# A change to a kernel

A Trainium2 kernel in raw Bass. Each change is traced through the code before it is run; then its result is given, and at the end why.

## The inputs

From the reference program:

~~~python
D_MODEL = 1024
BATCH = 1
SEQ = 512
DEPTH = 1
DEC_BATCH = 8
DEC_SEQ = 1
PAST_LEN = 4096
PAGE_SIZE = 128
W_SCONV = D_MODEL
K_SCONV = 3
W_CCONV = D_MODEL
K_CCONV = 31
D_IN_ALL = 3 * W_SCONV + 2 * W_CCONV + 2 * D_MODEL
N_EXPERTS = 64
TOP_K = 8
N_GROUPS = 8
TOPK_GROUPS = 4
D_EXPERT = D_MODEL // 4
D_SHARED = D_EXPERT
ROUTED_SCALE = 2.5
RMS_EPS = 1e-6
LN_EPS = 1e-5
kernel_name = "hybrid_gconv_conformer_moe_step"
_drawn_inputs = setup_inputs
def setup_inputs(seed: int = 0) -> dict:
    key = jax.random.key(seed)
    ks = list(jax.random.split(key, 40))
    nrm = lambda k, shape, s: jax.random.normal(k, shape, jnp.float32) * s
    L, D, E, F = DEPTH, D_MODEL, N_EXPERTS, D_EXPERT
    return {
        'x_prompt': nrm(ks[0], (BATCH, SEQ, D), 1.0),
        'x_sample': nrm(ks[1], (DEC_BATCH, DEC_SEQ, D), 1.0),
        'state_sconv': nrm(ks[2], (L, DEC_BATCH, K_SCONV - 1, W_SCONV), 1.0),
        'state_cconv': nrm(ks[3], (L, DEC_BATCH, K_CCONV - 1, W_CCONV), 0.5),
        'c_prompt': nrm(ks[4], (BATCH, D), 1.0),
        'c_sample': nrm(ks[5], (DEC_BATCH, D), 1.0),
        'w_ada': nrm(ks[6], (L, D, 6 * D), 0.5 * D ** -0.5),
        'b_ada': nrm(ks[7], (L, 6 * D), 0.02),
        'g_pre1': 1.0 + nrm(ks[8], (L, D), 0.02),
        'g_post1': 1.0 + nrm(ks[9], (L, D), 0.02),
        'g_pre2': 1.0 + nrm(ks[10], (L, D), 0.02),
        'g_post2': 1.0 + nrm(ks[11], (L, D), 0.02),
        'w_in': nrm(ks[12], (L, D, D_IN_ALL), D ** -0.5),
        'w_sconv': nrm(ks[13], (L, K_SCONV, W_SCONV), K_SCONV ** -0.5),
        'w_out_a': nrm(ks[14], (L, W_SCONV, D), W_SCONV ** -0.5),
        'w_cconv': nrm(ks[15], (L, K_CCONV, W_CCONV), K_CCONV ** -0.5),
        'b_cconv': nrm(ks[16], (L, W_CCONV), 0.02),
        'ln_g': 1.0 + nrm(ks[17], (L, W_CCONV), 0.02),
        'ln_b': nrm(ks[18], (L, W_CCONV), 0.02),
        'w_out_b': nrm(ks[19], (L, W_CCONV, D), W_CCONV ** -0.5),
        'b_out_b': nrm(ks[20], (L, D), 0.02),
        'w_o': nrm(ks[21], (L, D, D), D ** -0.5),
        'w_router': nrm(ks[22], (L, D, E), D ** -0.5),
        'e_bias': nrm(ks[23], (L, E), 0.01),
        'w1': nrm(ks[24], (L, E, D, F), D ** -0.5),
        'w3': nrm(ks[25], (L, E, D, F), D ** -0.5),
        'w2': nrm(ks[26], (L, E, F, D), F ** -0.5),
        'ws1': nrm(ks[27], (L, D, D_SHARED), D ** -0.5),
        'ws3': nrm(ks[28], (L, D, D_SHARED), D ** -0.5),
        'ws2': nrm(ks[29], (L, D_SHARED, D), D_SHARED ** -0.5),
    }
def setup_inputs(seed=0):
    import zlib
    import numpy as np
    out = dict(_drawn_inputs(seed))
    spreads = {}
    factors = {'g_post1': 3.122, 'g_post2': 8.0, 'ln_g': 5.758}
    for name, (base, spread) in spreads.items():
        noise = np.random.default_rng([zlib.crc32(name.encode()), seed]).standard_normal(out[name].shape)
        drawn = base * np.exp(spread * noise) if base else spread * noise
        out[name] = __import__('jax').numpy.asarray(drawn.astype(out[name].dtype))
    for name, factor in factors.items():
        out[name] = (out[name] * factor).astype(out[name].dtype)
    return out
~~~

## The kernel

This version passes the check below. Parts that the changes do not touch are left out, as marked.

~~~python
from contextlib import ExitStack
import concourse.bass as bass
from concourse import mybir
F32 = mybir.dt.float32
F32R = mybir.dt.float32r
F16 = mybir.dt.float16
I32 = mybir.dt.int32
U32 = mybir.dt.uint32
ALU = mybir.AluOpType
ACT = mybir.ActivationFunctionType
AX = mybir.AxisListType
ds = bass.ds
# ... lines 13 to 17 left out
def build_program(
    nc, x_prompt, x_sample, state_sconv, state_cconv, c_prompt, c_sample,
    w_ada, b_ada, g_pre1, g_post1, g_pre2, g_post2, w_in, w_sconv, w_out_a,
    w_cconv, b_cconv, ln_g, ln_b, w_out_b, b_out_b, w_o, w_router, e_bias,
    w1, w3, w2, ws1, ws3, ws2,
    y_prompt, y_sample, new_sconv_p, new_sconv_s, new_cconv_p, new_cconv_s,
):
# ... lines 25 to 27 left out
    T = NP + NS
    HT = T // 2
    C = D // P
    KS, KC = w_sconv.shape[1], w_cconv.shape[1]
    E, FE = w1.shape[1], w1.shape[3]
# ... lines 33 to 42 left out
    assert T % 2 == 0 and FT == 2 and C == 8 and LAST == NS and E == 64 and NP % P == 0
    h2_rows = nc.dram_tensor("h2_rows", (T, D), F32, kind="Internal").ap()
    y_rows = nc.dram_tensor("y_rows", (T * TOPK, D), F32, kind="Internal").ap()
    g2_rows = nc.dram_tensor("g2_rows", (NSEQ, D), F32, kind="Internal").ap()
    x1_dram = nc.dram_tensor("x1_dram", (T, D), F32, kind="Internal").ap()
    ctx = ExitStack()
    with ctx:
        def sb(name, shape, dt=F32):
            return ctx.enter_context(nc.sbuf_tensor(name, shape, dt))
        def sem(name):
            return ctx.enter_context(nc.semaphore(name))
        SLOT = 6144
        RING = 4
        R = C * T
        UNIT = C * P
        RAW0, SPLIT0, ROWS0 = 3 * R, 3 * R + 5 * UNIT, 3 * R + 9 * UNIT
        def parts(*sizes):
            with ExitStack() as inner:
                return [inner.enter_context(nc.sbuf_tensor(f"{n}", [P, size], dt)) for n, size, dt in sizes]
        DEEP = RING + 2
        w6 = parts(("w6", RING * SLOT + 2 * R + 2 * SLOT, F32))[0]
# ... lines 64 to 72 stand in the diff
        def tiles(t):
            return t[:, :].rearrange("p (c t) -> p c t", c=C)
        h_hi, h_lo, va_hi = (tiles(t) for t in s_areas[0:3])
# ... lines 76 to 82 stand in the diff
               for a in [RAW0 + n * UNIT for n in range(5)] + [RAW5, RAW5 + UNIT]]
        NU = 7
        tT = rflat[:, 2 * R:3 * R].rearrange("p (c t) -> p c t", c=C)
        late_w = rflat[:, 2 * R:2 * R + 4 * UNIT].rearrange("p (k n) -> p k n", k=C)
        ada_k = [rflat[:, a:a + 2 * UNIT] for a in [2 * k * UNIT for k in range(6)] + [SPLIT0 + 2 * UNIT, RAW5]]
        arow = rflat[:, ROWS0:ROWS0 + 512]
        assert RAW5 + 2 * UNIT <= RING * SLOT
        def region(n):
            return act5[:, n * R:(n + 1) * R].rearrange("p (c t) -> p c t", c=C)
        xT, hT, cv, va, mT = (region(n) for n in range(5))
        gb = hT
        x_tok = cv.rearrange("p c t -> p (c t)")[:, 0:4 * D].rearrange("p (i d) -> p i d", i=4)
        va_flat = act5[:, 3 * R:4 * R]
        x_stok = va_flat[0:NS, 0:D]
        c_tok = va_flat[0:NSEQ, D:2 * D]
        vrow = va_flat[:, 2 * D:2 * D + P]
        wcrow = va_flat[0:124, 2 * D + P:2 * D + 3 * P].rearrange("p (a c) -> p a c", a=2)
        sarow = va_flat[:, 2 * D + 3 * P:2 * D + 4 * P]
        p2row = va_flat[0:C, 2 * D + 4 * P:2 * D + 5 * P]
        assert 2 * D + 5 * P <= R
        sbrow = act5[0:120, 4 * R:4 * R + 2 * D].rearrange("p (a d) -> p a d", a=2)
        o = 2 * R + SLOT
        x1tok = act5[:, o:o + TT * D].rearrange("p (i d) -> p i d", i=TT)
        hx = ring[:, 0, 4 * D:6 * D].rearrange("p (b d) -> p b d", b=2)
        hflat = act5[:, R:2 * R]
        yb = hflat[:, 2 * D:4 * D].rearrange("p (b d) -> p b d", b=2)
        xflat = act5[:, 0:R]
# ... lines 110 to 118 left out
        assert o <= 2 * D
# ... lines 120 to 125 left out
        assert o <= R
        def slot_part(s_, a, n):
            if s_ < RING:
                return ring[:, s_, a:a + n]
            a += (s_ - RING) * SLOT + 2 * R
# ... lines 131 to 153 left out
        eactT = parts(("eactT", 256, F32))[0][:, :].rearrange("p (f s) -> p f s", f=2)
# ... lines 155 to 158 left out
        stB = act5[:, 4 * R + 2 * D:4 * R + 2 * D + C * NS * (KC - 1)].rearrange("p (c n) -> p c n", c=C)
        assert 2 * D + C * NS * (KC - 1) <= R
# ... lines 161 to 170 left out
        scr = sb("scr", [P, 4, T])
        ain, acs, abs_, vv = (scr[:, n, :] for n in range(4))
        rs = sb("rs", [P, T])
        tail = sb("tail", [P, C, 48])
        sflat = scr[:, :, :].rearrange("p n t -> p (n t)")
        one_of = act5[:, 2 * R + SLOT:2 * R + 2 * SLOT]
# ... lines 177 to 180 left out
        assert TT * (NA + NB) <= SLOT
# ... lines 182 to 197 left out
        scT = parts(("scT", C * P // CG, F32))[0][:, :].rearrange("p (c s) -> p c s", c=C)
# ... lines 199 to 223 left out
        out_done = sem("out_done")
# ... lines 225 to 229 left out
        w_raw = [sem(f"w_raw_{s}") for s in range(NU)]
        items_used = sem("items_used")
        dve_step = sem("dve_step")
        pool_step = sem("pool_step")
        names = ("w_hi w_lo ada_row arow_done ada_T h_dve va_hi_act va_lo_pool h_lo_dve cv_lo_dve m_lo_dve sg_done ain_done acs_done abs_done glu_done ada2_done u_done v_done va_done "
# ... lines 235 to 238 left out
                 "lt_act score0_dve score_s_act mask_dve rank_pe idx_dve table_dve late_chain t_dve "
                 "g_done m_done m_chain t_cp stat_mm sqd idx_ab idx_mm hx_T hx_done "
                 "m_hi_dve aff_act gp_pe gm_dve early_dve early_pe last_pass_dve x1t_T x1t_done x1t_dve h2_dve oneE_dve sh_mm sh_ev sh_act "
                 "idx_pe xe_dve ex1 ex3 ex_sil ex_mul exA ea_act "
                 "ex_y ex_yd gcopy scopy passed yb_free es_dve es_pe "
                 "yacc fin_sq root_act fin_out").split()
        S = {n: sem(n) for n in names}
        rows_out = [sem(f"rows_out{b}") for b in range(2)]
        xg_in = [sem(f"xg_in{b}") for b in range(2)]
        y_out = [sem(f"y_out{b}") for b in range(2)]
        y_first_in = sem("y_first_in")
        y_last_in = [sem(f"y_last_in{b}") for b in range(TT - 1)]
        order = tuple(range(TT))
        tile_out = [sem(f"tile_out{b}") for b in range(3)]
        g2_out, g2_in = sem("g2_out"), sem("g2_in")
        bank_of = (6, 0, 2, 4, 6)
        smp_in = sem("smp_in")
        LA = 7
        def flat(ap):
            return ap.rearrange("p c t -> p (c t)")
# ... lines 259 to 275 stand in the diff
        stat_no = {x: 2 + n for n, x in enumerate(stat_order)}
        square_no = {x: C + 1 + n for n, x in enumerate(square_order)}
        STATS = 1 + len(stat_order)
        root_no = {"A1": 1, "A2": 2, "B1": 3, "B2": 4}
        rs_no = {"A1": 3, "A2": 4, "B1": 5, "B2": 6}
        turn_no = {"A1": 1, "A2": C + 2, "B1": C + 3, "B2": 2 * C + 4}
        block = ctx.enter_context(nc.Block())
        @block.sync
        def _(sp):
            def w_src(t, col, n):
                return t[0, :, col:col + n].rearrange("(k p) n -> p k n", p=P)
            sp.dma_start(x_tok, x_prompt[0].rearrange("(i p) d -> p i d", p=P)).then_inc(x_in, 16)
            def passed():
                sp.sem_inc(S["passed"], 1)
            def input_weights(it, first=False):
                def ada_chunk(s):
                    chunk = it * 1024 + (s * 512 + 2 * D)
                    if not first:
                        chunk = sp.snap(chunk, min_val=2 * D, max_val=6 * D - 512)
                    sp.wait_ge(S["ada_row"], it * 2 + (s + 1))
# ... lines 296 to 298 left out
                for jj in range(2):
                    j = it * 2 + jj
                    for i, a in enumerate((4, 3, 0, 2, 1, 5, 6)):
                        if i == 5:
                            sp.wait_ge(S["ada_T"], 1)
                        sp.wait_ge(S["w_lo"], it * 14 + (NU * jj + i + 1))
                        passed()
                        sp.dma_start(raw[i], w_in[0, :, ds(j * P + a * D, P)].rearrange("(k p) n -> p k n", p=P)
                                     ).then_inc(w_raw[i], 16)
                        if first and jj == 0 and i == 0:
                            for k in range(C):
                                sp.dma_start(ada_k[k], w_ada[0, k * P:(k + 1) * P, 0:4 * 512]).then_inc(ada_in[k], 16)
                                if k == 3:
                                    st_rows = state_cconv.rearrange("l n k d -> (l n k) d").rearrange("(a r) d -> r a d", a=2)
                                    for r in (slice(0, 112), slice(112, 120)):
                                        sp.dma_start(sbrow[r], st_rows[r]).then_inc(st_in, 16)
                            sp.dma_start(ebias[:, :], e_bias.to_broadcast([P, E])).then_inc(late_in, 16)
                        if jj == 0 and i == 3:
                            ada_chunk(0)
                        if jj == 1 and i == 3:
                            ada_chunk(1)
            input_weights(0, True)
            with sp.Fori(1, C // 2) as it:
                input_weights(it)
            def up_weights(e, slot, both=((w1, 0), (w3, 1))):
                for w_, m in both:
                    sp.dma_start(w13[slot][:, m],
                                 w_[0, ds(e, 1), :, :].rearrange("a (p k) n -> p (a k n)", p=P)).then_inc(w_big[slot], 16)
# ... lines 327 to 349 stand in the diff
            up_weights(1, 2, ((w1, 0),))
            sp.wait_ge(rows_out[0], 16 * 3)
            sp.wait_ge(rows_out[1], 16 * 2)
            down_weights(5, 0)
            sp.wait_ge(S["idx_mm"], 1)
            up_weights(4, 5)
            down_weights(4, 5)
            sp.wait_ge(S["sh_mm"], 2 * FT)
            up_weights(5, 0)
            sp.wait_ge(S["table_dve"], 1)
            def refill(e, before, u):
                slot = (u + 1) % DEEP
                steps = sp.value_load(used_by[0:1, ds(before, 1)], min_val=1, max_val=STEPS)
                sp.wait_ge(S["ex3"], steps)
                passed()
                up_weights(e, slot)
                sp.wait_ge(S["ex_y"], steps + 1)
                passed()
                down_weights(e, slot)
            with sp.Fori(1, 4) as g:
# ... lines 370 to 432 left out
            sp.wait_ge(out_done, 16 * 6)
# ... lines 434 to 436 left out
        def _(pool):
# ... lines 438 to 445 left out
            pool.sem_inc(S["w_lo"], NU)
# ... lines 447 to 488 left out
            def split_lo(n, raw_slot, b):
                pool.wait_ge(S["w_hi"], n + 1)
                pool.tensor_tensor(wsplit[:, b, 1], raw[raw_slot], wsplit[:, b, 0], ALU.subtract).then_inc(S["w_lo"], 1)
# ... lines 492 to 502 left out
            with pool.Fori(0, C // 2) as it:
                for jj in range(2):
                    j = it * 2 + jj
                    for i in range(NU):
                        f = NU * jj + i
                        split_lo(it * 14 + (f + 2), (i + 2) % NU, f % 2)
                        if i == 3:
                            pool.wait_ge(S["acs_done"], j + 2)
                            pool.wait_ge(S["ain_done"], j + 2)
                            pool.wait_ge(S["v_done"], j + 1)
                            pool.tensor_tensor(up[:, KS - 1:], acs[:, 0:NP], ain[:, 0:NP], ALU.mult).then_inc(S["pool_chain"], 1)
                            pool.tensor_tensor(us[:, :, KS - 1], acs[:, NP:T], ain[:, NP:T], ALU.mult).then_inc(S["pool_chain"], 1)
                            pool.tensor_copy(us[:, :, 0:KS - 1],
                                             vecs[:, V_SA:V_SA + 128].rearrange("p (n k c) -> p n k c", n=NS, c=C)[:, :, :, ds(j, 1)]
                                             .rearrange("p n k c -> p n (k c)")).then_inc(S["pool_chain"], 1)
                            pool.wait_ge(S["pool_chain"], j * 4 + 3)
                            pool.tensor_copy(tail[:, ds(j, 1), 38:40].rearrange("p a n -> p (a n)"), up[:, NP:NP + 2]).then_inc(S["pool_chain"], 1)
                            pool.wait_ge(S["pool_chain"], j * 4 + 4)
                            pool.tensor_copy(tail[:, ds(j, 1), 40:48].rearrange("p a n -> p (a n)"), us[:, :, KS - 1]).then_inc(S["u_done"], 1)
                        if i == 5:
                            gated(j)
                        if jj == 1 and i in (2, 3, 4, 6):
                            with pool.If(it > C // 2 - 2):
                                for c in {2: (0, 1), 3: (2, 3), 4: (4, 5), 6: (6, 7)}[i]:
# ... lines 527 to 534 stand in the diff
                pool.wait_ge(S["sh_ev"], 2 * f + 2)
                pool.tensor_tensor(scr[:, 2 + f, :], sg[:, :], rs[:, :], ALU.mult).then_inc(S["sh_act"], 1)
            shared_gated(0)
            pool.wait_ge(rows_out[0], 16 * 3)
            pool.wait_ge(rows_out[1], 16 * 2)
            pool.wait_ge(S["idx_dve"], 2)
            pool.wait_ge(g2_out, 16)
            last_row, last_y = pool.alloc_register("last_row"), pool.alloc_register("last_y")
            pool.reg_mov(last_row, 4 * T - 1)
            pool.reg_mov(last_y, T * TOPK - 1)
            def wait_here():
                pool.sem_inc(S["passed"], 1)
            def gather(p, u):
                pool.tensor_copy(gidx[:, 4 * u:4 * u + 4], idxG[:, ds(p * 4, 4)]).then_inc(S["gcopy"], 1)
                pool.wait_ge(S["gcopy"], p + 1)
                wait_here()
                for g in range(4):
                    at = 4 * u + g
                    pool.indirect_dma_start(out=xgs[u][:, g * QR:(g + 1) * QR], out_offset=None,
                                            in_=h2_rows.rearrange("t (q d) -> (t q) d", q=4),
# ... lines 555 to 610 left out
        def _(act):
            def mark(ins, name):
                ins.then_inc(S[name], 1)
            def split_hi(raw_slot, b, loads):
                act.wait_ge(w_raw[raw_slot], loads)
                act.activation(wsplit[:, b, 0], raw[raw_slot], ACT.Copy).then_inc(S["w_hi"], 1)
# ... lines 617 to 637 left out
            mark(act.activation(xT[:, :, NP:T], ps[:, 5, 0:C * NS].rearrange("p (c s) -> p c s", c=C), ACT.Copy), "xs_act")
            act.wait_ge(S["cT_pe"], 1)
            act.wait_ge(consts, 12)
            mark(act.activation(scT[:, :, 0:NSEQ], ps[:, 4, 0:C * NSEQ].rearrange("p (c s) -> p c s", c=C), ACT.Copy), "cT_act")
            for c in range(C):
                act.wait_ge(S["xT_pe"], c + 1)
                mark(act.activation(xT[:, c, 0:NP], ps[:, c % 4, 0:NP], ACT.Copy), "xT_act")
# ... lines 645 to 649 left out
            mark(act.activation(rs[:, 0:3 * Q].rearrange("p (q n) -> p q n", q=3), ps[:, 1:4, 0:Q], ACT.Copy), "xrt_act")
            mark(act.activation(rs[:, 3 * Q:4 * Q], ps[:, 7, 0:Q], ACT.Copy), "xrt_act")
            W2 = NS * (KC - 1)
            for b in range(4):
                act.wait_ge(S["stB_pe"], b + 1)
                mark(act.activation(stB[:, 2 * b:2 * b + 2, :].rearrange("p c n -> p (c n)"), ps[:, 4 + b, 0:2 * W2],
                                    ACT.Copy), "stB_act")
            act.wait_ge(S["vecs_pe"], 1)
            mark(act.activation(vecs[:, 0:NV], ps[:, 1, 0:NV], ACT.Copy), "vecs_act")
            act.wait_ge(S["ada_row"], 1)
            mark(act.activation(arow, ps[:, 0, :], ACT.Copy), "arow_done")
            split_hi(1, 1, 16)
            for c in range(C):
# ... lines 663 to 668 left out
                mark(act.activation(h_hi[:, c, 0:NP], hT[:, c, 0:NP], ACT.Copy), "h_act")
            act.dma_start(new_cconv_s[0, :, 0:KC - 2, :], state_cconv[0, :, 1:KC - 1, :]).then_inc(out_done, 16)
            act.dma_start(new_sconv_s[0, :, 0:KS - 2, :], state_sconv[0, :, 1:KS - 1, :]).then_inc(out_done, 16)
            def va_split(c):
                act.wait_ge(S["va_done"], c + 2)
                act.activation(va_hi[:, c, :], va[:, c, :], ACT.Copy).then_inc(S["va_hi_act"], 1)
# ... lines 675 to 678 left out
            def ada_rows(row, before):
                act.wait_ge(S["ada_row"], row)
                act.wait_ge(S["ada_T"], before)
                act.activation(arow[:, 0:512], ps[:, 4, :], ACT.Copy).then_inc(S["arow_done"], 1)
            with act.Fori(0, C // 2) as it:
                for jj in range(2):
                    j = it * 2 + jj
                    for i in range(NU):
                        f = NU * jj + i
                        bank = 2 * (f % 2)
                        act.wait_ge(items_used, it * 14 + (f + 1))
                        split_hi((i + 2) % NU, f % 2, it * 32 + 16 * (jj + (i + 2) // NU + 1))
# ... lines 691 to 693 left out
                        elif i == 2:
                            act.wait_ge(S["u_done"], j + 1)
                            taken(lambda a, b: ain[:, a:b], ACT.Copy, bank, "ain_done")
                            act.wait_ge(S["glu_done"], j + 2)
                            act.activation(tail[:, ds(j, 1), 0:KC - 1].rearrange("p a n -> p (a n)"), glu[:, NP:NP + KC - 1], ACT.Copy)
                            act.activation(tail[:, ds(j, 1), KC - 1:KC - 1 + NS].rearrange("p a n -> p (a n)"),
                                           glus[:, :, KC - 1], ACT.Copy)
                        elif i == 3:
                            taken(lambda a, b: acs[:, a:b], ACT.Copy, bank, "acs_done")
                        elif i == 4:
                            act.wait_ge(S["va_done"], j + 1)
                            taken(lambda a, b: abs_[:, a:b], ACT.Copy, bank, "abs_done")
                        elif i == 5:
                            taken(lambda a, b: mT[:, ds(j, 1), a:b].rearrange("p c t -> p (c t)"), ACT.Sigmoid, bank, "g_done")
                        elif i == 6:
# ... lines 709 to 719 left out
            def next_unit(n):
                k = n - 56 + 2
                act.wait_ge(items_used, n + 1)
                split_hi(k % 4, n % 2, 16 * (8 + k // 4 + 1))
            def square(c):
                if c >= 4:
                    act.wait_ge(S["cen_dve"], 2 + max(1, c - 4))
                act.activation(scr[:, c % 4, :], cv[:, c, :], ACT.Square).then_inc(S["sqd"], 1)
# ... lines 728 to 749 left out
            next_unit(60)
            for j in range(2, 5):
                silu(j)
            next_unit(61)
            for j in range(5, C):
                silu(j)
            act.wait_ge(S["tails_pe"], 1)
            mark(act.activation(tailrows[:, :], ps[0:48, 6:8, :].rearrange("p b n -> p (b n)"), ACT.Copy), "tailrows_act")
            act.wait_ge(S["tails_pe"], 2)
            mark(act.activation(grow, ps[0:NSEQ, 4:6, :].rearrange("p b n -> p (b n)"), ACT.Copy), "tailrows_act")
            act.dma_start(wr, w_router[0].rearrange("(k p) e -> p k e", p=P)).then_inc(late_in, 16)
            act.wait_ge(S["tailrows_act"], 2)
            act.dma_start(g2_rows, grow).then_inc(g2_out, 16)
            act.dma_start(new_cconv_p[0, 0], tailrows[0:KC - 1, :]).then_inc(out_done, 16)
            act.dma_start(new_cconv_s[0, :, KC - 2, :], tailrows[KC - 1:KC - 1 + NS, :]).then_inc(out_done, 16)
            act.dma_start(new_sconv_p[0, 0], tailrows[38:40, :]).then_inc(out_done, 16)
            act.dma_start(new_sconv_s[0, :, KS - 2, :], tailrows[40:48, :]).then_inc(out_done, 16)
            for n in range(62, 72):
                next_unit(n)
            def split_ahead(n):
# ... lines 770 to 776 stand in the diff
                s, c = x.split()
                c, (a, b) = int(c), part[s[0]]
                if s[1] == "2":
# ... lines 780 to 786 stand in the diff
                mark(act.activation(sg[:, 0:n], ps[:, stat_bank[s], 0:n], ACT.Sqrt, bias=eps[:, 0:1]), "root_act")
            def root_rows(s):
                n, (a, b) = quarter[s[0]], part[s[0]]
# ... lines 790 to 799 stand in the diff
                for x in squares_after[u]:
                    square_of(x)
                if u == 8:
# ... lines 803 to 811 stand in the diff
                act.activation(x1tok[:, i, :], ps[:, 1:3, :].rearrange("p b n -> p (b n)"), ACT.Copy).then_inc(S["x1t_done"], 1)
            def x1_out(i):
                act.wait_ge(S["x1t_done"], i + 1)
                act.dma_start(x1_dram[i * P:(i + 1) * P, :], x1tok[:, i, :]).then_inc(spill, 16)
            lt = scr[:, 0, :]
            def logits_rows(h):
                a, b = part[h]
                act.wait_ge(S["logits_pe"], "AB".index(h) + 1)
                mark(act.activation(lt[:, a:b], ps[:, 0, 0:wide[h]], ACT.Copy), "lt_act")
            root("B1")
            x1_rows(0)
            root_rows("B1")
            x1_out(0)
            for c in range(4):
                square_of(f"B2 {c}")
            x1_rows(1)
            for c in range(4, C):
                square_of(f"B2 {c}")
            root("B2")
            x1_out(1)
            logits_rows("A")
# ... lines 833 to 849 left out
            def h2_rows_out(i):
# ... lines 851 to 854 left out
                elif i == 4:
                    act.wait_ge(rows_out[0], 16 * 2)
                act.activation(t[0:n, :], ps[0:n, 4:6, :].rearrange("p b n -> p (b n)"), ACT.Copy).then_inc(S["hx_done"], 1)
# ... lines 858 to 865 left out
            def shared_value(f):
                act.wait_ge(S["sh_mm"], 2 * f + 2)
                act.activation(rs[:, 0:HALF], ps[:, 3 - 3 * f, HALF:2 * HALF], ACT.Copy)
                act.activation(rs[:, HALF:T], ps[:, 2, 0:T - HALF], ACT.Copy).then_inc(S["sh_ev"], 1)
# ... lines 870 to 878 left out
            def evict(p, u):
                act.wait_ge(S["ex_y"], p + 1)
                act.wait_ge(S["yb_free"], p + 1)
                act.activation(yb[:, 1 - u, :], ps[:, 4:6, :].rearrange("p b n -> p (b n)"), ACT.Copy).then_inc(S["ex_yd"], 1)
# ... lines 883 to 886 left out
            def one_pass(p, u):
                evict(p, u)
                for f in range(FT):
# ... lines 890 to 892 left out
                    act.activation(eactT[:, f, :], ps[:, 2 + f, 2 * P:3 * P], ACT.Copy).then_inc(S["ea_act"], 1)
# ... lines 894 to 904 left out
            for n in range(TT):
                rows, f = (P if order[n] < TT - 1 else LAST), bank_of[n]
                act.wait_ge(S["stat_mm"], STATS + n + 1)
                act.activation(sflat[0:rows, 0:D], ps[0:rows, f:f + 2, :].rearrange("p b n -> p (b n)"), ACT.Square,
# ... lines 909 to 912 left out
        def _(dve):
# ... lines 914 to 921 left out
            def bc(ap, n):
                return ap.unsqueeze(len(ap.shape)).to_broadcast(list(ap.shape) + [n])
# ... lines 924 to 930 left out
            tt(hT[:, :, NP:T], xT[:, :, NP:T], xT[:, :, NP:T], ALU.mult).then_inc(S["xsq_dve"], 1)
            for c in range(C):
                dve.wait_ge(S["xT_act"], c + 1)
                tt(hT[:, c, 0:NP], xT[:, c, 0:NP], xT[:, c, 0:NP], ALU.mult).then_inc(S["xsq_dve"], 1)
# ... lines 935 to 937 left out
            for c in range(C):
                link(tt(hT[:, c, :], xT[:, c, :], rs[:, :], ALU.mult), "xn_dve", wait=False)
# ... lines 940 to 962 left out
            with dve.Fori(0, C // 2) as it:
                for jj in range(2):
# ... lines 965 to 973 left out
                    dve.wait_ge(items_used, it * 14 + (NU * jj + 2))
# ... lines 975 to 987 left out
                    for k in range(2, KC):
# ... lines 989 to 992 left out
                        elif k == 6:
                            chain(dve.tensor_reduce(smp[:, 0, :], tmps[:, :, :], AX.X, ALU.add))
                        elif k == 8:
                            chain(ts(at(cv[:, ds(j, 1), NP:T]), smp[:, 0, :], vecs[:, ds(j + V_BC, 1)], None, ALU.add))
                        elif k == 16:
# ... lines 998 to 1000 left out
                        elif k in (18, 20):
# ... lines 1002 to 1004 left out
                        elif k == 22:
                            chain(tt(tmps[:, :, 0:KS], us[:, :, :], ws.to_broadcast([P, NS, KS]), ALU.mult))
                        elif k == 24:
                            dve.tensor_reduce(vv[:, NP:T], tmps[:, :, 0:KS], AX.X, ALU.add).then_inc(S["v_done"], 1)
                        elif k == 26 and jj == 1:
# ... lines 1010 to 1017 left out
                    assert n[0] == KA, n[0]
# ... lines 1019 to 1021 left out
            def merge_a(j):
                dve.wait_ge(items_used, 57 + j)
# ... lines 1024 to 1035 left out
            for c in range(1, C):
                dve.wait_ge(S["sqd"], c + 1)
                link(tt(sg[:, :], scr[:, 0, :] if c == 1 else sg[:, :], scr[:, c % 4, :], ALU.add), "cen_dve")
# ... lines 1039 to 1053 left out
            with dve.Fori(0, 2) as it:
                for jj in range(4):
                    j = it * 4 + jj
                    dve.wait_ge(items_used, it * 4 + (65 + jj))
# ... lines 1058 to 1066 left out
                    tt(m_lo[:, ds(j, 1), :].rearrange("p a t -> p (a t)"), mj, hj, ALU.subtract).then_inc(S["m_lo_dve"], 1)
# ... lines 1068 to 1077 left out
            def residual(h):
                a, b = part[h]
                e = min(b, NP)
                for c in range(C + 1):
                    if c < C:
                        stt(out=tT[:, c, a:e], in0=tT[:, c, a:e], scalar=ada[:, 2, c, 0:1], in1=rs[:, a:e],
                            op0=ALU.mult, op1=ALU.mult).then_inc(S["t_dve"], 1)
                    if c > 0:
                        dve.wait_ge(S["t_dve"], turn_no[h + "1"] + c)
                        tt(xT[:, c - 1, a:b], xT[:, c - 1, a:b], tT[:, c - 1, a:b], ALU.add).then_inc(S["x1_dve"], 1)
            turned_root("A1")
            residual("A")
            turned_root("A2")
            for c in range(C):
                link(tt(hT[:, c, 0:HALF], xT[:, c, 0:HALF], rs[:, 0:HALF], ALU.mult), "x1n_dve", wait=False)
# ... lines 1093 to 1095 left out
            turned_root("B1")
            link(tt(smp[:, :, :], tT[:, :, NP:T], ada[:, 2, :, 1:NSEQ], ALU.mult))
            link(tt(tT[:, :, NP:T], smp[:, :, :], rs[:, NP:T].unsqueeze(1).to_broadcast([P, C, NS]), ALU.mult))
            residual("B")
            turned_root("B2")
            link(tt(smp[:, :, :], xT[:, :, NP:T], rs[:, NP:T].unsqueeze(1).to_broadcast([P, C, NS]), ALU.mult))
            link(tt(smp[:, :, :], smp[:, :, :], s1[:, :, 1:NSEQ], ALU.mult))
            link(tt(hT[:, :, NP:T], smp[:, :, :], ada[:, 3, :, 1:NSEQ], ALU.add), "h2_s_dve")
            for c in range(C):
                link(tt(hT[:, c, HALF:NP], xT[:, c, HALF:NP], rs[:, HALF:NP], ALU.mult), "x1n_dve", wait=False)
# ... lines 1106 to 1211 left out
            link(ts(one64[0:1, :], beyond, RING - 1.5, 2.0 * R, ALU.is_gt, ALU.mult))
            link(ts(beyond, beyond, 1.0, float(SLOT), ALU.add, ALU.mult))
# ... lines 1214 to 1298 left out
        def _(pe):
# ... lines 1300 to 1318 left out
            def quarter_stat(bank, src, c):
                for q in range(CG):
                    ins = mm(ps[32 * q:32 * q + 32, bank, 0:Q], avg[:, 0:32], src[:, q * Q:(q + 1) * Q], start=(c == 0), stop=(c == C - 1))
# ... lines 1322 to 1370 left out
            def product(bank, w, src):
                for h, (a, b) in enumerate(half):
                    for k in range(C):
                        ins = mm(ps[:, bank + h, 0:HT], w[:, k, :], src[:, k, a:b], start=(k == 0), stop=(k == C - 1))
                return ins
            def split_product(n, b, bank, hi, lo):
                pe.wait_ge(S["w_lo"], n + NU + 1)
                for h, (p, q) in enumerate(half):
                    for k in range(C):
                        mm(ps[:, bank + h, 0:HT], wsplit[:, b, 0, k, :], hi[:, k, p:q], start=(k == 0), stop=False)
                        mm(ps[:, bank + h, 0:HT], wsplit[:, b, 0, k, :], lo[:, k, p:q], start=False, stop=False)
                        ins = mm(ps[:, bank + h, 0:HT], wsplit[:, b, 1, k, :], hi[:, k, p:q], start=False, stop=(k == C - 1))
                ins.then_inc(items_used, 1)
            def first_product(n, b, bank, hi, lo, hi_done, lo_done, apart=0):
                pe.wait_ge(S["w_lo"], n + NU + 1)
                def high(k):
                    pe.wait_ge(S[hi_done], k + 1)
                    for a in range(2):
                        for h, (p, q) in enumerate(half):
                            mm(ps[:, bank + h, 0:HT], wsplit[:, b, a, k, :], hi[:, k, p:q], start=(k == 0 and a == 0), stop=False)
                def low(k):
                    pe.wait_ge(S[lo_done], k + 1)
                    for h, (p, q) in enumerate(half):
                        ins = mm(ps[:, bank + h, 0:HT], wsplit[:, b, 0, k, :], lo[:, k, p:q], start=False, stop=(k == C - 1))
# ... lines 1395 to 1401 left out
                ins.then_inc(items_used, 1)
# ... lines 1403 to 1413 left out
            with pe.Fori(0, C // 2) as it:
                for jj in range(2):
                    j = it * 2 + jj
                    for i in range(NU):
                        f = NU * jj + i
                        if i < 2:
                            pe.wait_ge(S["g_done"], it * 4 + (2 * jj + i + 1))
                        elif i == 2:
# ... lines 1422 to 1427 left out
                        elif jj == 0 and i == 3:
                            pe.wait_ge(S["ada2_done"], it + 1)
                            ada_turn(0, it * 2 + 2)
                        elif jj == 0 and i == 6:
                            ada_chunk(it * 32 + 32, it * 2 + 2)
                        elif jj == 1 and i == 1:
# ... lines 1434 to 1442 left out
            for j in range(C):
# ... lines 1444 to 1451 left out
                elif j == 3:
                    pe.wait_ge(S["cen_dve"], 2 + C - 1)
                    mark(mean_of(6, sg), "stat_mm")
                elif j == 5:
# ... lines 1456 to 1468 left out
                    split_product(it * 4 + (64 + jj), jj % 2, 2 * (jj % 2), s_hi, cv_lo)
            pe.wait_ge(S["m_done"], 16)
            pe.wait_ge(S["tailrows_act"], 2)
            def to_all(s):
                n = quarter[s[0]]
                pe.wait_ge(S["t_dve"], turn_no[s])
                for q in range(CG):
                    ins = mm(ps[:, 4 + q, 0:n], pick[32 * q:32 * q + 32, :], sg[32 * q:32 * q + 32, 0:n],
                             start=True, stop=True)
                mark(ins, "stat_mm")
            def statistic(x):
                s, c = x.split()
                if s == "all":
                    to_all(c)
                    return
                n, at, c = quarter[s[0]], part[s[0]][0], int(c)
                pe.wait_ge(S["sqd"], square_no[x])
                for q in range(CG):
                    ins = mm(ps[32 * q:32 * q + 32, stat_bank[s], 0:n], avg[:, 0:32], scr[:, c % 4, at + q * n:at + (q + 1) * n],
                             start=(c == 0), stop=(c == C - 1))
# ... lines 1489 to 1497 stand in the diff
                    pe.wait_ge(S["t_cp"], u - 1)
                for k in range(C):
                    if u == 0:
                        pe.wait_ge(S["m_hi_dve"], k + 1)
                    mm(out, hi[:, k, :], m_hi[:, k, a:b], start=(k == 0), stop=False)
                    mm(out, lo[:, k, :], m_hi[:, k, a:b], start=False, stop=False)
                    if u == 0:
                        pe.wait_ge(S["m_lo_dve"], k + 1)
                    ins = mm(out, hi[:, k, :], m_lo[:, k, a:b], start=False, stop=(k == C - 1))
                ins.then_inc(items_used, 1)
            for u in range(2 * C):
                half_product(u)
                for x in stats_after[u]:
                    statistic(x)
            def x1_T(i):
                n = P if i < TT - 1 else LAST
                b = (1, 1, 6, 4, 1)[i]
                for c in range(C):
                    ins = tr(ps[0:n, b + c // 4, (c % 4) * P:(c % 4 + 1) * P], xT[:, c, i * P:i * P + n], ident[:, :])
                ins.then_inc(S["x1t_T"], 1)
            def logits(h):
                a, b = part[h]
                for k in range(C):
                    if h == "A":
                        pe.wait_ge(S["h2_dve"], k + 1)
                    elif k < C - 2:
# ... lines 1524 to 1529 left out
            def shared_up(f, m, h, k0=0, k1=C):
                w = ws13[:, m].rearrange("p (k n) -> p k n", k=C)[:, :, f * P:(f + 1) * P]
                a, b = part[h]
                at = HALF * m if h == "A" else 0
                bank = 3 - 3 * f if h == "A" else 1 + m
                for k in range(k0, k1):
                    ins = mm(ps[:, bank, at:at + b - a], w[:, k, :], hT[:, k, a:b], start=(k == 0), stop=(k == C - 1))
                if h == "B" and k1 == C:
                    ins.then_inc(S["sh_mm"], 1)
            pe.wait_ge(S["t_cp"], 16)
            x1_T(0)
            statistic("B1 7")
            statistic("all B1")
            pe.wait_ge(late_in, 32)
            pe.wait_ge(S["t_cp"], 17)
            logits("A")
            pe.wait_ge(S["x1t_done"], 1)
            x1_T(1)
            pe.wait_ge(w_late, 16 * C + 32)
            shared_up(0, 0, "A", 0, 4)
            for c in range(4):
                statistic(f"B2 {c}")
            shared_up(0, 0, "A", 4, C)
            for c in range(4, C):
                statistic(f"B2 {c}")
            statistic("all B2")
            pe.wait_ge(S["x1t_done"], 2)
            x1_T(4)
            pe.wait_ge(S["lrt_act"], 6)
            x1_T(2)
            x1_T(3)
# ... lines 1561 to 1567 stand in the diff
            for i in range(TT):
                n = P if i < TT - 1 else LAST
                ins = mm(ps[0:n, 6, i * E:(i + 1) * E], scr[:, 0, i * P:i * P + n], fold2, start=True, stop=True)
            mark(ins, "logits_pe")
            def h2_T(i):
                n = P if i < TT - 1 else LAST
                if i > 0:
                    pe.wait_ge(S["hx_done"], i)
                for c in range(C):
                    ins = tr(ps[0:n, 4 + c // 4, (c % 4) * P:(c % 4 + 1) * P], hT[:, c, i * P:i * P + n], ident[:, :])
# ... lines 1578 to 1584 stand in the diff
            shared_up(0, 0, "B", 4, C)
            pe.wait_ge(S["mask_dve"], 1)
            for i in range(TT):
                for q in range(i):
                    mm(ps[:, 6, i * E:(i + 1) * E], ones16[:, :], mask16[:, q, :], start=(q == 0), stop=False)
                mm(ps[:, 6, i * E:(i + 1) * E], upper[:, :], mask16[:, i, :], start=(i == 0), stop=True)
            for i in range(TT):
                ins = mm(ps[:, 6, RE:RE + E], ones16[:, :], mask16[:, i, :], start=(i == 0), stop=(i == TT - 1))
            mark(ins, "rank_pe")
            h2_T(3)
            shared_up(0, 1, "B")
            h2_T(4)
            shared_up(1, 0, "A")
            for i in range(TT):
                pe.wait_ge(S["idx_ab"], i + 1)
                for k in range(TOPK):
                    ins = mm(ps[:, 7, 0:2 * JOBS], oneA[:, i, k // 2, :, k % 2],
                             oneB[:, i, k // 2, :, :, k % 2].rearrange("p a n -> p (a n)"), start=(i == 0 and k == 0),
                             stop=(i == TT - 1 and k == TOPK - 1))
            ins.then_inc(S["idx_mm"], 1)
# ... lines 1605 to 1614 left out
            shared_up(1, 1, "A")
            pe.wait_ge(S["sh_ev"], 1)
            shared_up(1, 0, "B")
            pe.wait_ge(S["sh_ev"], 2)
            shared_up(1, 1, "B")
# ... lines 1620 to 1682 left out
            def shared_down(n):
                i, f = order[n], bank_of[n]
                rows = P if i < TT - 1 else LAST
                for h in range(2):
                    for k in range(FT):
                        mm(ps[0:rows, f + h, :], scr[:, 2 + k, i * P:i * P + rows], ws2_in[k][:, h * 512:(h + 1) * 512],
# ... lines 1689 to 1710 left out
            def gated_rows(n, h, src):
                i, f = order[n], bank_of[n]
                for c in range(2):
                    for b in range(4):
                        part, n = src[i][0] if b < src[i][0][1] else src[i][1]
# ... lines 1716 to 1742 left out
_INS = ['x_prompt', 'x_sample', 'state_sconv', 'state_cconv', 'c_prompt', 'c_sample', 'w_ada', 'b_ada',
        'g_pre1', 'g_post1', 'g_pre2', 'g_post2', 'w_in', 'w_sconv', 'w_out_a', 'w_cconv', 'b_cconv', 'ln_g', 'ln_b',
        'w_out_b', 'b_out_b', 'w_o', 'w_router', 'e_bias', 'w1', 'w3', 'w2', 'ws1', 'ws3', 'ws2']
def kernel(**inputs):
# ... lines 1747 to 1762 left out
    return tuple(r.results[0][f"out_{i}_dram"] for i in range(len(shapes)))
~~~

## The check

Each version is built for the chip and then run in the instruction-level simulator with its race detector on. The run must end, and the outputs must be finite and agree with the reference within bounds. A version can fail by a data race, a semaphore race, a deadlock, NaN or inf, wrong values, a read of memory that it has not written, or a refusal by the build. The simulator fills memory that was never written with NaN and refuses most reads of bytes that still belong to an earlier tile.

## Change 1, to the kernel above

~~~diff
--- before.py
+++ after.py
@@ -64,9 +64,12 @@
         slot_at = [s_ * SLOT + (2 * R if s_ >= RING else 0) for s_ in range(DEEP)]
         s_areas = parts(("h_s_hi", R, F32R), ("h_lo_m_hi", R, F32R), ("va_hi", R, F32R), ("rawpad", 5 * UNIT, F32),
                         ("wsplit", 4 * UNIT, F32R))
+        k_areas = parts(("before_k", RAW0, F32), ("last7_lo", UNIT, F32R), ("raws", 3 * UNIT, F32), ("last7_hi", UNIT, F32R),
+                        ("before_last6", 4 * UNIT + 512, F32), ("last6", 2 * UNIT, F32R))
+        last7 = [k_areas[n][:, :].rearrange("p (k n) -> p k n", k=C) for n in (3, 1)]
+        last6 = k_areas[5][:, :].rearrange("p (a k n) -> p a k n", a=2, k=C)
         ring = sb("ring", [P, RING, SLOT])
-        w3_hi, w3_lo = (t[:, :].rearrange("p (k n) -> p k n", k=C) for t in parts(
-            ("before_w3", 2 * R + SLOT, F32), ("w3_hi", UNIT, F32R), ("w3_lo", UNIT, F32R))[1:3])
+        kept = parts(("before_kept", 2 * R, F32), ("kept", 8 * UNIT, F32R))[1][:, :].rearrange("p (b a k n) -> p b a k n", b=4, a=2, k=C)
         x_areas = parts(("xpad", 2 * R, F32), ("cv_lo", R, F32R), ("va_lo", R, F32R), ("m_lo", R, F32R))
         xe = parts(("before_xe", R + D, F32), ("xe", D, F32))[1][:, :].rearrange("p (c s) -> p c s", c=C)
         act5 = sb("act5", [P, 5 * R])
@@ -76,7 +79,9 @@
         s_hi, m_hi = h_hi, h_lo
         cv_lo, va_lo, m_lo = (tiles(t) for t in x_areas[1:4])
         wsplit = s_areas[4][:, :].rearrange("p (b a k n) -> p b a k n", b=2, a=2, k=C)
-        w_turn = [(wsplit[:, b, 0], wsplit[:, b, 1]) for b in range(2)] + [(w3_hi, w3_lo)]
+        w_kept = [(t[:, b, 0], t[:, b, 1]) for t, n in ((wsplit, 2), (kept, 4)) for b in range(n)]
+        w_kept += [(last6[:, 0], last6[:, 1]), tuple(last7)]
+        assert 8 * UNIT <= 2 * R
         rflat = ring[:, :, :].rearrange("p s n -> p (s n)")
         RAW5 = ROWS0 + 512
         raw = [rflat[:, a:a + UNIT].rearrange("p (k n) -> p k n", k=C)
@@ -259,17 +264,18 @@
         half = [(0, HT), (HT, T)]
         HALF = 2 * P
         part = {"A": (0, HALF), "B": (HALF, T)}
+        turn_of_B = (6, 7, 0, 1, 2, 3, 4, 5)
+        item = list(range(C)) + list(turn_of_B)
         wide = {"A": HALF, "B": T - HALF}
         quarter = {"A": HALF // 4, "B": (T - HALF) // 4}
         stat_bank = {"A1": 6, "A2": 4, "B1": 3, "B2": 4}
-        stats_after = {0: [], 8: ["A1 7"], 9: ["B1 0", "all A1"], 10: ["B1 1"], 11: ["B1 2", "A2 0", "A2 1"],
-                       12: ["B1 3", "A2 2", "A2 3", "A2 4"], 13: ["B1 4", "A2 5", "A2 6", "A2 7"], 14: ["B1 5", "all A2"], 15: ["B1 6"]}
+        stats_after = {0: [], 8: ["A1 7"], 9: ["B1 0", "all A1"], 10: ["B1 1"], 11: ["B1 2", "A2 0", "A2 1", "A2 2", "A2 3"],
+                       12: ["B1 3", "A2 4", "A2 5", "A2 6", "A2 7"], 13: ["B1 4", "all A2"], 14: ["B1 5"], 15: ["B1 6"]}
         for u in range(1, C):
             stats_after[u] = [f"A1 {u - 1}"]
         squares_after = {u: [f"A1 {u}"] if u < C else [f"B1 {u - C}"] for u in range(2 * C)}
-        squares_after[10] += ["A2 0", "A2 1"]
-        squares_after[11] += ["A2 2", "A2 3", "A2 4"]
-        squares_after[12] += ["A2 5", "A2 6", "A2 7"]
+        squares_after[10] += [f"A2 {c}" for c in range(4)]
+        squares_after[11] += [f"A2 {c}" for c in range(4, C)]
         last_stats = ["B1 7", "all B1"] + [f"B2 {c}" for c in range(C)] + ["all B2"]
         stat_order = [x for u in range(2 * C) for x in stats_after[u]] + last_stats
         square_order = [x for u in range(2 * C) for x in squares_after[u]] + [f"B2 {c}" for c in range(C)]
@@ -327,23 +333,23 @@
             def down_weights(e, slot):
                 sp.dma_start(w2raw[slot],
                              w2[0, ds(e, 1), :, :].rearrange("a (p k) n -> p (a k) n", p=P)).then_inc(w2_in[slot], 16)
-            for k in range(4 * C):
-                w = (w_out_a, w_out_b, w_o, w_o)[k // C]
+            for k in range(3 * C):
+                w = (w_out_a, w_out_b, w_o)[k // C]
                 sp.wait_ge(S["w_lo"], 56 + k + (1 if k < 4 else 4))
                 sp.dma_start(raw[k % 4], w_src(w, k % C * P, P)).then_inc(w_raw[k % 4], 16)
                 if k in (20, 21):
                     sp.wait_ge(items_used, 72)
                     sp.dma_start(ws13[:, k - 20].rearrange("p (k n) -> p k n", k=C), w_src((ws1, ws3)[k - 20], 0, FE)).then_inc(w_late, 16)
-                elif k in (23, 25):
-                    up_weights(3, 4, (((w1, 0), (w3, 1))[(k - 23) // 2],))
-                elif k == 27:
-                    down_weights(3, 4)
-            sp.wait_ge(items_used, 88)
+            sp.wait_ge(S["w_lo"], 80 + NU)
+            up_weights(1, 2, ((w3, 1),))
+            sp.wait_ge(items_used, 72 + C + 4)
             sp.wait_ge(out_done, 16 * 6)
             up_weights(2, 3)
             down_weights(2, 3)
-            up_weights(1, 2, ((w3, 1),))
             down_weights(1, 2)
+            sp.wait_ge(items_used, 72 + C + 7)
+            up_weights(3, 4)
+            down_weights(3, 4)
             sp.wait_ge(S["x1_dve"], 2 * C)
             up_weights(0, 1)
             down_weights(0, 1)
@@ -527,8 +533,10 @@
                                     va_rest(c)
             for n in range(58, 72):
                 split_lo(n, (n - 56) % 4, n % 2)
-            for n in range(72, 88):
-                hi, lo = w_turn[(n - 72) % 3]
+            for n in range(72, 80):
+                hi, lo = w_kept[n - 72]
+                if n == 73:
+                    pool.wait_ge(S["m_lo_dve"], C)
                 pool.wait_ge(S["w_hi"], n + 1)
                 pool.tensor_tensor(lo, raw[(n - 56) % 4], hi, ALU.subtract).then_inc(S["w_lo"], 1)
             def shared_gated(f):
@@ -770,7 +778,9 @@
                 act.wait_ge(items_used, max(72, n - 2))
                 k = n - 56
                 act.wait_ge(w_raw[k % 4], 16 * (8 + k // 4 + 1))
-                act.activation(w_turn[(n - 72) % 3][0], raw[k % 4], ACT.Copy).then_inc(S["w_hi"], 1)
+                if n == 78:
+                    act.wait_ge(out_done, 16 * 6)
+                act.activation(w_kept[n - 72][0], raw[k % 4], ACT.Copy).then_inc(S["w_hi"], 1)
             split_ahead(74)
             preload(ACT.Sqrt)
             def square_of(x):
@@ -780,7 +790,8 @@
                     act.wait_ge(S["x1_dve"], c + 1 + (C if s[0] == "B" else 0))
                 if c >= 4:
                     act.wait_ge(S["stat_mm"], stat_no[f"{s} {c - 4}"])
-                act.activation(scr[:, c % 4, a:b], (tT if s[1] == "1" else xT)[:, c, a:b], ACT.Square).then_inc(S["sqd"], 1)
+                src = xT[:, c, a:b] if s[1] == "2" else tT[:, turn_of_B[c] if s == "B1" else c, a:b]
+                act.activation(scr[:, c % 4, a:b], src, ACT.Square).then_inc(S["sqd"], 1)
             def root(s):
                 n = quarter[s[0]]
                 act.wait_ge(S["stat_mm"], stat_no[f"{s} {C - 1}"])
@@ -790,10 +801,10 @@
                 act.wait_ge(S["stat_mm"], stat_no[f"all {s}"])
                 mark(act.activation(rs[:, a:b].rearrange("p (q t) -> p q t", q=4), ps[:, 4:8, 0:n], ACT.Copy), "lrt_act")
             for u in range(2 * C):
-                j, h = u % C, "AB"[u // C]
+                j, h = item[u], "AB"[u // C]
                 a, b = part[h]
                 act.wait_ge(items_used, 73 + u)
-                if u < 2 * C - 3:
+                if u < C - 3:
                     split_ahead(75 + u)
                 act.activation(tT[:, j, a:b], ps[:, u % 3, 0:wide[h]], ACT.Copy).then_inc(S["t_cp"], 1)
                 act.wait_ge(S["t_cp"], u + 2)
@@ -803,9 +814,9 @@
                     root("A1")
                 elif u == 9:
                     root_rows("A1")
+                elif u == 12:
+                    root("A2")
                 elif u == 13:
-                    root("A2")
-                elif u == 14:
                     root_rows("A2")
             def x1_rows(i):
                 act.wait_ge(S["x1t_T"], i + 1)
@@ -1489,9 +1500,10 @@
                 mark(ins, "stat_mm")
             def half_product(u):
                 a, b = part["AB"[u // C]]
-                hi, lo = w_turn[u % 3]
+                hi, lo = w_kept[item[u]]
                 out = ps[:, u % 3, 0:b - a]
-                pe.wait_ge(S["w_lo"], 72 + u + NU + 1)
+                if u < C:
+                    pe.wait_ge(S["w_lo"], 72 + u + NU + 1)
                 if u == 1:
                     pe.wait_ge(S["m_done"], 17)
                 if u >= 3:
@@ -1561,7 +1573,7 @@
             pe.wait_ge(S["h2_s_dve"], 1)
             pe.wait_ge(S["lt_act"], 1)
             logits("B")
-            shared_up(0, 1, "A", 0, 4)
+            shared_up(0, 1, "A", 0, 1)
             pe.wait_ge(S["lt_act"], 2)
             pe.wait_ge(S["x1t_dve"], 2)
             pe.wait_ge(S["p2_dve"], 3)
@@ -1578,7 +1590,7 @@
                 ins.then_inc(S["hx_T"], 1)
             pe.wait_ge(S["x1t_dve"], TT - 2)
             h2_T(0)
-            shared_up(0, 1, "A", 4, C)
+            shared_up(0, 1, "A", 1, C)
             h2_T(1)
             shared_up(0, 0, "B", 0, 4)
             h2_T(2)
~~~

### Trace

1. The diff, hunk by hunk.
   - Views: `w3_hi/w3_lo` go. `last7`, `last6` (over the ring) and `kept` (over act5) arrive, and `w_kept` lists eight (hi, lo) pairs.
   - Tables: `turn_of_B`, `item`, `stats_after` and `squares_after` change.
   - SP: the `w_o` loads drop from 16 to 8, and expert loads move behind `w_lo` 87, `items_used` 84 and `items_used` 87.
   - Pool: lo for n=72..79 only, plus a wait on `m_lo_dve`.
   - ACT: hi goes into `w_kept`, with an `out_done` wait at n=78. The B1 square source is permuted, splitting ends at u=4, and the A2 root moves to u=12 and its rows to u=13.
   - PE: `half_product` uses `w_kept[item[u]]` and waits on `w_lo` only for u<8. `shared_up(0,1,"A")` is split at k=1.

2. Addresses, in fp32 words per partition: R=4160, UNIT=1024, SLOT=6144, ring 24576, RAW0=12480, SPLIT0=17600, ROWS0=21696, RAW5=22208.
   - k_areas: last7_lo 12480..13504 (=raw[0]), last7_hi 16576..17600 (=raw[4]), last6 22208..24256 (=raw[5], raw[6]).
   - Index order `(3, 1)` gives (hi, lo). wsplit 17600..21696 holds items 0 and 1.
   - `kept` begins 2R past the ring's end, so it is act5[8320..16512]: item 2 8320..10368, item 3 ..12416, item 4 ..14464, item 5 ..16512.
   - 8192 <= 8320, so the assert holds and region 4 (16640 up, mT/m_lo) is untouched. k_areas ends at 24256, inside the ring. `w_kept` has 2+4+1+1 = 8 entries. The new views are F32R, as wsplit is.

3. Is `kept` free when first written? It covers cv/cv_lo and va/va_lo. `split_ahead(74)` has `act.wait_ge(items_used, max(72, n - 2))`, that is 72, so items 0..71 have finished, among them every product that takes `cv_lo` or `va_lo`. Could DVE still read cv while merging item 71? The printed merge line is `tt(m_lo[...], mj, hj, ALU.subtract)`, and m_lo lies at 16640 and above. The definitions of mj and hj and the merge's other lines (1058-1066) are left out. Pool waits for `m_lo_dve` 8, but ACT's hi(74) does not. The removed w3 pair also wrote act5 at 14464 behind the same `items_used` wait, but that was va, not cv. Nothing printed has DVE reading cv then; this stays a residual doubt.

4. Can the `m_lo_dve` wait lock up? It needs eight DVE increments, from items 64..71. Their weights are split before n=73 on Pool, and PE needs lo(73) only at u=1. SP's k=21 needs `w_lo` 81, which is lo(73) and follows. No cycle.

5. Feeding n=74..79. SP loads k=23 after `w_lo` 83, which is lo(75); hi(75) is issued at u=0 after `items_used` 73. ACT does hi(79) at u=4 after `items_used` 77. Its wait for k=23 is 16*(8+5+1) = 224 on `w_raw[3]`, the same formula as before. The last lo makes `w_lo` 79+8 = 87, and `sp.wait_ge(S["w_lo"], 80 + NU)` is 87. It is met exactly.

6. Does item 7 overwrite a live raw tile? Its lo lands on raw[0], whose last use is k=20 (n=76). `w_hi` 80 puts ACT's read before the write, and Pool's too: hi(79) waits `items_used` 77, and product u=4 waited `w_lo` 84, which is lo(76). No later `w_o` load reaches raw[0], since k ends at 23. Its hi lands on raw[4], unused by `raw[k % 4]`. n=79 itself reads raw[3] at 15552..16576, which ends where hi starts. Disjoint.

7. Does last6 overwrite tail rows still being stored? The place of `tailrows` is left out. At n=78 ACT waits `out_done` 96, the six DMAs it issued earlier: two state shifts and four tail stores. n=79 follows on the same engine, so both tiles are covered. Reads of raw[5]/raw[6] precede item 56. grow is stored under `g2_out`, and its place is left out too; the old loads of slots 2, 3 and 4 had no wait on that either.

8. Expert loads against weights still wanted in the B half. u=8..15 run items 6,7,0,1,2,3,4,5.
   - `up_weights(1, 2, ((w3, 1),))`: with w1, w3, w2 in order in a slot (the layout lines are left out), w3 of slot 2 is 14336..16384. That misses last7_lo and last7_hi, and all raws were read by `w_lo` 87.
   - `items_used` 84: u=0..11 done, so items 6,7,0,1 are spent. Slot 3 (18432..24576) and w2 of slot 2 (16384..18432) cover exactly wsplit, last6 and last7_hi.
   - `items_used` 87: u=14 done, items 2,3,4 spent. Slot 4 is 8320..14464 and stops where item 5 starts.
   - w1 of slot 2 is loaded after `x1_dve` 16, hence after u=15.

9. x1tok starts at 14464, over item 5. `x1_rows(0)` waits `x1t_T`, which PE raises after all 16 half products. The Trainium skill's TensorE page says matmuls complete in program order, so item 5's reads are over.

10. `half_product`: u>=8 drops the `w_lo` wait, but u=7 already waited for 87, which covers every pair. Bank reuse: `t_cp` u-1 is the copy of u-3. Each w_kept pair is written once, so no split overwrites it before its second use.

11. Square and stat order. ACT u=10 issues B1 2, A2 0..3. Do A2 0..3 overwrite A1 4..7 in `scr`? `root("A1")` at u=8 waited for stat A1 7. At u=11, A2 4 waits stat A2 0; PE does B1 2 and A2 0..3 after product 11, with squares from u=10. After product 12 PE does B1 3 and A2 4..7, with squares from u=11. ACT's `root("A2")` at u=12 waits A2 7. After product 13 come B1 4 (square u=12) and all A2, which needs DVE's turn of the u=12 root; `root_rows("A2")` at u=13 follows. No circular wait.

12. x1 for the A2 squares: `root_rows("A1")` is at u=9, so DVE's `residual("A")` can raise `x1_dve` 1..8 before ACT waits at u=10. B1 c reads `tT[:, turn_of_B[c], a:b]`, which ACT copied at u=8+c with the `t_cp` wait. DVE's residual on tT touches A columns only. The sum over channels does not depend on the permutation. The stat list keeps 36 entries, so `STATS` is unchanged.

13. PSUM. A2 accumulates in bank 4 from product 11 on. all A1 used 4..7 and was read at u=9, before A2's squares. all A2 writes 4..7 after the root read bank 4, through `t_dve`. B1 stays in bank 3, which none of these touch. The PSUM page warns that a start clears a bank's bits: between `shared_up(0,1,"A",0,1)` and `(1, C)`, the printed PE lines use banks 6, 7, 4 and 5, so bank 3's open group survives. `(0,0,"A")` in the same bank is already complete.

14. Weighing. No certain fault appears. The riskiest new access is SP's refill of slot 4 under items 2..4, closed by `sp.wait_ge(items_used, 72 + C + 7)` with item 5 starting at 14464. What remains is hi(74) over cv against unseen DVE merge lines; if DVE used that area, a data race would come first. The forecast is a pass.

Verdict before the run: it passes the check (chance of passing: 83 in 100).

### Result

The version passed the check.

## Why change 1 passed

A near version failed with a data race:

~~~text
RaceCondition: Single-core race (core 0)
WRITE(kept) without proper synchronization with prior op READ(m_lo) which is PE instruction #3824, but this WRITE is only synchronized with PE instructions through #3817.
Prior Instruction I-5943 :  PE Matmult out=[dt.float32@ps_set+512:[[4096, 128], [1, 256]]] in=[dt.float32r@m_lo_set:[[4160, 128], [1, 256]], dt.float32r@kept_set+4096:[[12288, 128], [1, 128]]] start_tensor_calc=False stop_tensor_calc=False tile_size=(128, 128) tile_position=(0, 0) 
[cut]
~~~

From that version to this one (the hunks that bear on the fault; 6 others are left out):

~~~diff
--- before.py
+++ after.py
@@ -65,6 +65,10 @@
         s_areas = parts(("h_s_hi", R, F32R), ("h_lo_m_hi", R, F32R), ("va_hi", R, F32R), ("rawpad", 5 * UNIT, F32),
                         ("wsplit", 4 * UNIT, F32R))
+        k_areas = parts(("before_k", RAW0, F32), ("last7_lo", UNIT, F32R), ("raws", 3 * UNIT, F32), ("last7_hi", UNIT, F32R),
+                        ("before_last6", 4 * UNIT + 512, F32), ("last6", 2 * UNIT, F32R))
+        last7 = [k_areas[n][:, :].rearrange("p (k n) -> p k n", k=C) for n in (3, 1)]
+        last6 = k_areas[5][:, :].rearrange("p (a k n) -> p a k n", a=2, k=C)
         ring = sb("ring", [P, RING, SLOT])
-        kept = parts(("before_kept", 2 * R, F32), ("kept", 12 * UNIT, F32R))[1][:, :].rearrange("p (b a k n) -> p b a k n", b=6, a=2, k=C)
+        kept = parts(("before_kept", 2 * R, F32), ("kept", 8 * UNIT, F32R))[1][:, :].rearrange("p (b a k n) -> p b a k n", b=4, a=2, k=C)
         x_areas = parts(("xpad", 2 * R, F32), ("cv_lo", R, F32R), ("va_lo", R, F32R), ("m_lo", R, F32R))
         xe = parts(("before_xe", R + D, F32), ("xe", D, F32))[1][:, :].rearrange("p (c s) -> p c s", c=C)
@@ -76,6 +80,7 @@
         cv_lo, va_lo, m_lo = (tiles(t) for t in x_areas[1:4])
         wsplit = s_areas[4][:, :].rearrange("p (b a k n) -> p b a k n", b=2, a=2, k=C)
-        w_kept = [(t[:, b, 0], t[:, b, 1]) for t, n in ((wsplit, 2), (kept, 6)) for b in range(n)]
-        assert 12 * UNIT <= 2 * SLOT
+        w_kept = [(t[:, b, 0], t[:, b, 1]) for t, n in ((wsplit, 2), (kept, 4)) for b in range(n)]
+        w_kept += [(last6[:, 0], last6[:, 1]), tuple(last7)]
+        assert 8 * UNIT <= 2 * R
         rflat = ring[:, :, :].rearrange("p s n -> p (s n)")
         RAW5 = ROWS0 + 512
~~~

The easiest place to break is the memory for items 6 and 7 of `w_o`. Every half product reads `m_lo` through `mm(out, hi[:, k, :], m_lo[:, k, a:b], ...)`, so act5[16640..20800] must stay intact until u=15.

In the near version `kept` had 12 units, 8320..20608. Its items 6 and 7 were 16512..18560 and 18560..20608, on top of `m_lo`; its assert compared only with `2 * SLOT`.

The message fits. The reader writes ps+512, bank 1, with weights at kept+4096, item 4's hi, and m_lo at offset 0: product u=4. `split_ahead(78)` waits `max(72, n - 2)`, that is `items_used` 76, which covers u=0..3 only. The cut message does not print the writer's instruction; likely it is ACT's hi for n=78, at 16512..17536, over m_lo's first channel 16640..17160.

Now `kept` has 8 units and ends at 16512, 128 words below `m_lo`; `assert 8 * UNIT <= 2 * R` (8192 against 8320) keeps it there. `w_kept += [(last6[:, 0], last6[:, 1]), tuple(last7)]` puts the last two items in the ring.

The rule, from the message: a write must be ordered after earlier reads of the same bytes.

The trace in hindsight. Step 2 decided it: `kept` is act5[8320..16512] and m_lo at "16640 up" is untouched, the very overlap that broke the near version. Step 14 ranked the slot 4 refill above it.

False: step 8, "cover exactly wsplit, last6 and last7_hi": 16384..24576 also holds 16384..16576, 21696..22208 and 24256..24576. Step 13, "banks 6, 7, 4 and 5": the PE lines printed between the two parts of `shared_up(0, 1, "A", ...)` use 6, 4 and 5; bank 7 comes later, with `oneA`. Neither changes the outcome.

Step 3 (DVE merge lines), step 7 (places of `tailrows` and `grow`) and step 8 (slot layout) rested on left-out lines. The pass shows no race there in the simulator; on a chip, not run.

To carry over. When a change keeps all weights resident by overlaying them on a shared area, add up the last item's end against every operand still read by later products, here `m_lo` up to u=15; a wait on earlier products does not cover that read.
